# A change to a kernel

A Trainium2 kernel in raw Bass. Each change is traced through the code before it is run; then its result is given, and at the end why.

## The inputs

From the reference program:

~~~python
D_MODEL = 1024
BATCH = 1
SEQ = 512
DEPTH = 2
DEC_BATCH = 8
DEC_SEQ = 16
PAST_LEN = 256
CHUNK = 64
N_EVEN = (DEPTH + 1) // 2
N_ODD = DEPTH // 2
POOL_WINDOWS = (2, 4, 8, 16)
N_POOL_GROUPS = len(POOL_WINDOWS)
D_POOL = D_MODEL // 2
POOL_GROUP = D_POOL // N_POOL_GROUPS
POOL_HIST = max(POOL_WINDOWS) - 1
SG_CHUNK = 128
D_SG = D_MODEL // 2
SG_HEADS = 4
SG_HEAD = D_SG // SG_HEADS
D_IN_EVEN = D_POOL + 2 * D_SG
GLA_HEADS = 4
GLA_DK = D_MODEL // 2 // GLA_HEADS
GLA_DV = D_MODEL // GLA_HEADS
GLA_GATE_RANK = 16
GLA_TAU = 16.0
D_QK = GLA_HEADS * GLA_DK
D_V = GLA_HEADS * GLA_DV
D_IN_ODD = 2 * D_QK + 2 * D_V + GLA_GATE_RANK
D_FF = -(-8 * D_MODEL // (3 * 256)) * 256
EPS = 1e-6
kernel_name = "streaming_pool_sgmlp_gla_hybrid_step"
_drawn_inputs = setup_inputs
def setup_inputs(seed: int = 0) -> dict:
    key = jax.random.key(seed)
    ks = jax.random.split(key, 32)
    nrm = lambda k, shape, s: jax.random.normal(k, shape, jnp.float32) * s
    gain = lambda k, shape: 1.0 + 0.05 * jax.random.normal(k, shape, jnp.float32)
    return {
        'x_prompt': nrm(ks[0], (BATCH, SEQ, D_MODEL), 1.0),
        'x_sample': nrm(ks[1], (DEC_BATCH, DEC_SEQ, D_MODEL), 1.0),
        'state_pool': nrm(ks[2], (N_EVEN, DEC_BATCH, POOL_HIST, D_POOL), 1.0),
        'state_gla': nrm(ks[3], (N_ODD, DEC_BATCH, GLA_HEADS, GLA_DK, GLA_DV), 1.0),
        'pre_mix_g': gain(ks[4], (DEPTH, D_MODEL)),
        'post_mix_g': gain(ks[5], (DEPTH, D_MODEL)),
        'pre_ffn_g': gain(ks[6], (DEPTH, D_MODEL)),
        'post_ffn_g': gain(ks[7], (DEPTH, D_MODEL)),
        'w_in_even': nrm(ks[8], (N_EVEN, D_MODEL, D_IN_EVEN), D_MODEL ** -0.5),
        'w_pool': nrm(ks[9], (N_EVEN, N_POOL_GROUPS, POOL_GROUP, POOL_GROUP), POOL_GROUP ** -0.5),
        'pool_scale': 1.0 + 0.1 * jax.random.normal(ks[10], (N_EVEN, D_POOL), jnp.float32),
        'ln_v_g': gain(ks[11], (N_EVEN, D_SG)),
        'ln_v_b': nrm(ks[12], (N_EVEN, D_SG), 0.02),
        'w_s': nrm(ks[13], (N_EVEN, SG_HEADS, SG_CHUNK, SG_CHUNK), SG_CHUNK ** -0.5),
        'b_s': 1.0 + 0.1 * jax.random.normal(ks[14], (N_EVEN, SG_HEADS, SG_CHUNK), jnp.float32),
        'w_out_even': nrm(ks[15], (N_EVEN, D_POOL + D_SG, D_MODEL), (D_POOL + D_SG) ** -0.5),
        'w_in_odd': nrm(ks[16], (N_ODD, D_MODEL, D_IN_ODD), D_MODEL ** -0.5),
        'w_gate2': nrm(ks[17], (N_ODD, GLA_GATE_RANK, D_QK), GLA_GATE_RANK ** -0.5),
        'b_gate': 1.0 + 0.1 * jax.random.normal(ks[18], (N_ODD, D_QK), jnp.float32),
        'g_onorm': gain(ks[19], (N_ODD, D_V)),
        'w_out_odd': nrm(ks[20], (N_ODD, D_V, D_MODEL), D_V ** -0.5),
        'w_ffn_gate': nrm(ks[21], (DEPTH, D_MODEL, D_FF), D_MODEL ** -0.5),
        'w_ffn_up': nrm(ks[22], (DEPTH, D_MODEL, D_FF), D_MODEL ** -0.5),
        'w_ffn_down': nrm(ks[23], (DEPTH, D_FF, D_MODEL), D_FF ** -0.5),
    }
def setup_inputs(seed=0):
    import zlib
    import numpy as np
    out = dict(_drawn_inputs(seed))
    spreads = {}
    factors = {'ln_v_b': 2.879}
    for name, (base, spread) in spreads.items():
        noise = np.random.default_rng([zlib.crc32(name.encode()), seed]).standard_normal(out[name].shape)
        drawn = base * np.exp(spread * noise) if base else spread * noise
        out[name] = __import__('jax').numpy.asarray(drawn.astype(out[name].dtype))
    for name, factor in factors.items():
        out[name] = (out[name] * factor).astype(out[name].dtype)
    return out
~~~

## The kernel

This version passes the check below. Parts that the changes do not touch are left out, as marked.

~~~python
from contextlib import ExitStack
import concourse.bass as bass
import numpy as np
from concourse import mybir
F32 = mybir.dt.float32
F32R = mybir.dt.float32r
U32 = mybir.dt.uint32
ACT = mybir.ActivationFunctionType
ALU = mybir.AluOpType
P = 128
D = 1024
KB = D // P
PROMPT, STREAMS, STEP = 512, 8, 16
T = PROMPT + STREAMS * STEP
TT = T // P
HALF = T // 2
# ... lines 17 to 19 left out
SG = 512
HEADS, DK, DV = 4, 128, 256
TAU = 16.0
CHUNK = 64
D_FF = 2816
UW = 2 * P
PAIRS = D_FF // UW
# ... lines 27 to 33 stand in the diff
for _pairs, _part in zip(BEFORE, PARTS):
    for _p in _pairs:
        FF_UNIT[_p] = 2 * len(FF_UNIT) + sum(n for _, n in FF_DOWN)
    FF_DOWN.append((2 * len(FF_UNIT) + sum(n for _, n in FF_DOWN), len(_part)))
# ... lines 38 to 47 left out
for _n, (_u, _units) in enumerate(FF_DOWN):
# ... lines 49 to 60 left out
    before = sum(p > pairs[-1] for pairs in BEFORE) * 4 if layer == 0 else 0
# ... lines 62 to 78 left out
SO_NORMED = [_NORMS.index(("kv", h)) + 1 for h in range(HEADS)]
O_NORMED = [_NORMS.index(("norm", t)) + 1 for t in range(PROMPT // P)]
TURNS = [tuple(n) for what, *n in CORE if what == "turn"]
def before(step, kind):
    return sum(what == kind for what, *_ in CORE[:CORE.index(step)])
def encoder(nc, a):
    with ExitStack() as ctx:
        base, end = nc.sbuf_base, nc.sbuf_usable_end
        base = (base + 63) // 64 * 64
        def at(name, offset, shape, dt=F32, parts=P):
            size = 4 * int(np.prod(shape))
            assert base + offset + size <= end, (name, base + offset + size, end)
            return nc.alloc_sbuf_tensor_at(name, [parts, *shape], dt, offset=base + offset)
        K20, K10, K5 = 20480, 10240, 5120
        o_x, o_xh, o_xl, o_y, o_hh, o_hl = (i * K20 for i in range(6))
# ... lines 94 to 99 left out
        o_gate = o_diag + 2560
        o_up = o_gate + K5
        o_late = o_up + K5
        o_const = o_late + K10
        x = at("x", o_x, [KB, T])
        xh = at("xh", o_xh, [KB, T], F32R)
        xl = at("xl", o_xl, [KB, T], F32R)
        y = at("y", o_y, [KB, T])
        hh = at("hh", o_hh, [4, T], F32R)
        hl = at("hl", o_hh + K10, [4, T], F32R)
# ... lines 110 to 112 left out
        rs = at("rs", o_rs, [T])
        sq = at("sq", o_sq, [2, T])
        acc = at("acc", o_acc, [2, T])
        gate = at("gate", o_gate, [2, T])
        up = at("up", o_up, [2, T])
# ... lines 118 to 122 left out
        xq = at("xq", o_x, [KB, T], F32R)
# ... lines 124 to 126 left out
        B11 = frames_block(4, o_late)
# ... lines 128 to 134 left out
        tri = cst[:, P:4 * P].rearrange("p (m t) -> p m t", m=3)
# ... lines 136 to 138 left out
        gains = at("gains", o_const + 2880, [ROWS])
        small = at("small", o_const + 3200, [130])
        elast = at("elast", o_const + 3744, [HEADS, 2 * STREAMS])
# ... lines 142 to 145 left out
        bend = small[:, 110:126]
        uT = at("uT", o_y, [4, T])
        v = at("v", o_y + K10, [TT, SG])
        xin = at("xin", o_y, [TT, D])
        junk = at("junk", o_hl + 6016, [D])
        xg = at("xg", o_hl + 6016 + 4 * D, [4, 4, P])
        AW = 16 + PROMPT + STREAMS * 32
# ... lines 153 to 157 left out
        wsT = at("wsT", o_late, [2, 4, P])
        wpool = at("wpool", o_late + 4096, [4, P])
        lng = at("lng", o_late + 6144, [SG])
        lnb = at("lnb", o_late + 8192, [SG])
        gv = at("gv", o_y, [TT, SG])
        zb = at("zb", o_y + K10, [2, T])
        bs = at("bs", o_gate + 4096, [2, 4 * P])
        hist = at("hist", o_sq, [SG])
        a_last = at("a_last", o_sq + 2048, [4, P])
        wsn = at("wsn", o_acc, [2, 4, P])
        a_out = at("a_out", o_acc, [2, SG])
# ... lines 169 to 185 stand in the diff
        att = at("att", o_sq, [3, 4 * P])
        qm = at("qm", o_sq + 6144, [HEADS, 2, P])
        S = [at("S0", o_gate, [HEADS, DV]), at("S1", o_gate + 4096, [HEADS, DV]), at("S2", o_x + 16384, [HEADS, DV])]
        km = (kend[:, 4], at("km_odd", o_diag, [SG])[:])
        yF = at("yF", o_y, [TT, D])
        xF = at("xF", o_xh, [TT, D])
        gF = at("gF", o_late, [D])
        yg = at("yg", o_xl, [TT, D])
        ps = ctx.enter_context(nc.psum_tensor("ps", [P, 8, 512], F32))
        flat = ps[:].rearrange("p b n -> p (b n)")
        def sem(name):
            return ctx.enter_context(nc.semaphore(name))
        w_loaded = [sem("w_loaded0"), sem("w_loaded1")]
        w_hi, w_lo, w_used = sem("w_hi"), sem("w_lo"), sem("w_used")
        acc_empty = sem("acc_empty")
# ... lines 201 to 223 left out
        silu_done, hid_done, hid_hi, hid_lo = sem("silu_done"), sem("hid_done"), sem("hid_hi"), sem("hid_lo")
        x_spilled, x_back, xn_done = sem("x_spilled"), sem("x_back"), sem("xn_done")
        t_sums, b_hi, b_ready = sem("t_sums"), sem("b_hi"), sem("b_ready")
        s_sums, raw_hi = sem("s_sums"), sem("raw_hi")
# ... lines 228 to 237 stand in the diff
        att_full, att_done, kv_full, s_done = sem("att_full"), sem("att_done"), sem("kv_full"), sem("s_done")
        o_full, skv_full, ss_done = sem("o_full"), sem("skv_full"), sem("ss_done")
        so_full, o_squared, o_ms, o_rstd, o_normed = (sem(n) for n in ("so_full", "o_squared", "o_ms", "o_rstd", "o_normed"))
        r_full_piece, r_scaled, r_silu, gated = (sem(n) for n in ("r_full_piece", "r_scaled", "r_silu", "gated"))
# ... lines 242 to 245 left out
        right_full, left_full = sem("right_full"), sem("left_full")
        y_gained, tile_ms, tile_rstd = sem("y_gained"), sem("tile_ms"), sem("tile_rstd")
        first_scaled, first_ready = sem("first_scaled"), sem("first_ready")
        out_ready, stores = sem("out_ready"), sem("stores")
# ... lines 250 to 256 stand in the diff
        SCORES_BANK, TURN_BANK, O_BANK, KV_BANK = 2, 3, 4, 6
        PRE0 = 0
        X0 = [(i, t) for i in range(2) for t in range(TT)]
# ... lines 260 to 269 left out
        def mixed_k(mv_, k):
            return mv_[0][:, k, 0:T] if k < 4 else mv_[1][:, k, :]
# ... lines 272 to 276 left out
        BOUNDS = (
            dict(n=0, gp=POST_MIX, gq=PRE_FFN, g=G_FF0, x=X_FF0, u=U_FF0),
            dict(n=1, gp=POST_FFN, gq=PRE_MIX + 8, g=G_QK, x=X_IN1, u=U_QK),
            dict(n=2, gp=POST_MIX + 8, gq=PRE_FFN + 8, g=G_FF1, x=X_FF1, u=U_FF1),
# ... lines 281 to 297 left out
        def span(b, n=T):
            return flat[:, 512 * b:512 * b + n]
        def halved(t):
            return t.rearrange("p (h n) -> p h n", h=2)
        def two(t, k):
            return t[:, bass.ds(k, 2), :].rearrange("p m (h n) -> p m h n", h=2)
        def rs_twice():
            return halved(rs[:]).unsqueeze(1).broadcast_to([P, 2, 2, HALF])
        def tile(t):
            return slice(t * P, (t + 1) * P)
# ... lines 308 to 357 left out
        def gain(row):
            return gains[:, row:row + 1]
# ... lines 360 to 373 left out
        def _(sp):
# ... lines 375 to 381 left out
            def load_ffn(layer):
                for n, part in enumerate(PARTS):
# ... lines 384 to 395 left out
            sp.dma_start(rows[0:ROWS, :], a["rows"]).then_inc(rows_loads, 16)
# ... lines 397 to 405 left out
            load(U_V + 1, a["w_in_even"][0, SG:, 4 * UW:], wait=False)
# ... lines 407 to 423 left out
            for sem_ in states_out:
                sp.wait_ge(sem_, 16 * HEADS // 2)
# ... lines 426 to 429 left out
            for t in range(TT):
                dst = a["y_prompt"][0, tile(t), :] if t < 4 else a["y_sample"].rearrange("b s d -> (b s) d")
                if t == TT - 1:
                    sp.wait_ge(out_ready, t + 1)
                    sp.dma_start(dst[:, 0:SG], yF[:, t, 0:SG]).then_inc(stores, 16)
# ... lines 435 to 440 left out
            for sem_ in states_out:
                sp.wait_ge(sem_, 16 * HEADS // 2)
            sp.wait_ge(prompt_out, 16)
        @block.tensor
        def _(pe):
# ... lines 446 to 739 left out
            pe.transpose(ps[:, 0, 0:ROWS], rows[0:ROWS, :], ident[0:ROWS, 0:ROWS]).then_inc(rows_full, 1)
# ... lines 741 to 749 left out
            vh, vl = views(U_V, 4, SG, 0, SG)
# ... lines 751 to 798 left out
            def pooled_products(i):
                gr, b = YA[i]
                pe.wait_ge(pooled_done, 2 * i + 2)
                pe.matmul(span(b)[:, 0:PROMPT], wpool[:, gr, :], winB[:, gr, 16:16 + PROMPT], start=True, stop=True)
                pe.matmul(span(b)[:, PROMPT:T], wpool[:, gr, :],
                          winB[:, gr, 16 + PROMPT:].rearrange("p (b s) -> p b s", s=32)[:, :, 16:], start=True, stop=True).then_inc(ya_full, 1)
            def gate_products(i):
                for h in range(2):
                    for t in range(TT):
                        last = pe.matmul(span(0, 2 * T)[:, T * h:T * (h + 1)][:, tile(t)], v[:, t, tile(2 * i + h)], wsT[:, int(t == 4), 2 * i + h, :], start=True, stop=True)
# ... lines 809 to 834 left out
            for gr in range(4):
                pe.transpose(ps[0:HIST, 4, tile(gr)], winA[:, gr, 1 + PROMPT:16 + PROMPT], ident)
# ... lines 837 to 871 left out
            pe.wait_ge(acc_empty, G_QKS[1] - 1)
            for m in range(2):
                if m == 1:
                    spread(pre_norm(1), norm_banks(G_QK)[2])
                for h in range(2):
                    last = part(views(U_QKS[1]), banks4(G_QKS[1]), xh, xl, m, h, range(KB), KB)
# ... lines 878 to 899 stand in the diff
                b = KT_BANK[h]
                if h < 3:
                    pe.wait_ge(vv_done, (5, 8, 10)[h])
# ... lines 903 to 906 left out
                for t in range(TT):
                    last = pe.transpose(span(b)[:, tile(t)], cum[:, h, tile(t)], ident)
                last.then_inc(kt_full, 1)
            def scores(t):
                if t == 4:
                    pe.wait_ge(kt_done, HEADS)
                    pe.wait_ge(km_done, HEADS)
                else:
                    pe.wait_ge(att_done, t + 1)
                for h in range(HEADS):
                    last = pe.matmul(ps[:, SCORES_BANK, tile(h)], qk[:, 4 + h, tile(t)], qk[:, h, tile(t)], start=True, stop=True)
                last.then_inc(att_full, 1)
            def kv_free(step):
                if before(step, "kv"):
                    pe.wait_ge(ss_done, 4 * before(step, "kv"))
                if before(step, "kvp"):
                    pe.wait_ge(s_done, before(step, "kvp"))
# ... lines 924 to 950 left out
            def keys_values(t, p):
# ... lines 952 to 954 left out
                for h in (2 * p, 2 * p + 1):
                    for odd in range(2):
                        rows_ = slice(CHUNK * odd, CHUNK * odd + CHUNK)
# ... lines 958 to 960 left out
            def frames_out(t):
                pe.wait_ge(att_done, t + 2)
                pe.wait_ge(o_normed, O_NORMED[t] - 1)
                for h in range(HEADS):
                    pe.matmul(span(O_BANK, D)[:, h * DV:(h + 1) * DV], att[:, t % 2, tile(h)], vv[:, t, h * DV:(h + 1) * DV],
                              start=(h % 2 == 0), stop=False, skip_group_check=True)
                pe.wait_ge(s_mid, 2 * t + 2)
                for h in range(HEADS):
                    for odd in range(2):
                        c = 2 * t + odd
                        out = span(O_BANK, D)[CHUNK * odd:CHUNK * odd + CHUNK, h * DV:(h + 1) * DV]
                        last = pe.matmul(out, qk[:, h, c * CHUNK:(c + 1) * CHUNK], state(c)[:, h, :], start=False, stop=True, skip_group_check=True)
                last.then_inc(o_full, 1)
            def r_piece(n):
                u, (m, h) = U_R + n // 4, divmod(n % 4, 2)
                if n < 2:
                    pe.wait_ge(vv_done, TT + n + 1)
# ... lines 978 to 981 left out
                for k in range(KB):
                    for i, (w, mv_) in enumerate(((vh, xh), (vh, xl), (vl, xh))):
# ... lines 984 to 1014 left out
            pe.wait_ge(o_normed, HEADS + 4)
# ... lines 1016 to 1026 left out
        def _(dve):
            steps = [0]
            def step(ins, n=1):
                steps[0] += n
                ins.then_inc(dve_step, 1)
                dve.wait_ge(dve_step, steps[0])
# ... lines 1033 to 1049 left out
            def norm_diag(n, r, eyes, out):
                dve.wait_ge(rstd_done, n + 1)
                shape = list(out.shape)
                dve.tensor_tensor(out, eyes.unsqueeze(1).broadcast_to(shape), r.unsqueeze(2).broadcast_to(shape), ALU.mult).then_inc(diag_done, 1)
# ... lines 1054 to 1061 left out
            def x_lo(B, i):
                dve.wait_ge(xh_done, B["x"] + i + 1)
                dve.scalar_tensor_tensor(half(xl, i), half(x, i), gain(B["gq"] + i % KB), f32(half(xh, i)), ALU.mult, ALU.subtract).then_inc(xl_done, 1)
# ... lines 1065 to 1289 left out
            def y_tile(t, cols, add, bank):
                dst = yF[:, t, cols]
                src = ps[:, bank, 0:cols.stop - cols.start]
                ins = dve.tensor_tensor(dst, dst, src, ALU.add) if add else dve.tensor_copy(dst, src)
# ... lines 1294 to 1371 left out
            dve.tensor_copy(gains[:], ps[:, 0, 0:ROWS]).then_inc(rows_done, 1)
# ... lines 1373 to 1376 left out
            def x0_gained(j):
# ... lines 1378 to 1381 left out
                dve.tensor_tensor(xg[:, j % 4], x0_half(j), gains[:, k:k + 4].unsqueeze(2).broadcast_to([P, 4, P]), ALU.mult).then_inc(xg_done, 1)
            def v0_low(n, wait, done):
                dve.wait_ge(wait, 1)
                cols = slice(2 * SG * n, 2 * SG * (n + 1))
# ... lines 1386 to 1405 left out
            def v_stats(t):
                m = mv[:, 2 * (t % 2):2 * (t % 2) + 2]
                dve.wait_ge(v_gelu, t + 1)
                step(dve.bn_stats(bn6, gv[:, t, :]))
                step(dve.bn_aggr(m, bn6))
                dve.tensor_scalar(vms[:, t % 2:t % 2 + 1], m[:, 1:2], EPS, None, ALU.add).then_inc(vms_done, 1)
            dve.wait_ge(small_loads, 16 * SMALL_LOADS)
            dve.tensor_copy(bs[:, 1, :].rearrange("p (h b s) -> p h b s", h=4, s=STEP),
                            bs[:, 0, :].rearrange("p (h t) -> p h t", h=4)[:, :, 0:STEP].unsqueeze(2).broadcast_to([P, 4, STREAMS, STEP]))
# ... lines 1415 to 1426 left out
            dve.tensor_copy(winA[:, :, 16 + PROMPT:].rearrange("p g (b s) -> p g b s", s=32)[:, :, :, 1:16],
                            ps[:, 5, :].rearrange("p (g n) -> p g n", g=4)[:, :, 0:STREAMS * HIST].rearrange("p g (b s) -> p g b s", s=HIST)).then_inc(hist_done, 1)
            for n in range(2):
                dve.wait_ge(ws_full, n + 1)
                dve.tensor_tensor(wsT[:, n], ps[:, 6 + n, :].rearrange("p (h t) -> p h t", h=4),
                                  tri[:, 2 * n:2 * n + 1, :].broadcast_to([P, 4, P]), ALU.mult).then_inc(ws_done, 1)
            dve.wait_ge(rs_done, 1)
            stream_r = rs[:, PROMPT:].rearrange("p (b s) -> p b s", s=STEP)
            def a_frames(i):
                dve.wait_ge(w_used, used(U_AU + i))
                src, g0, n = banks4(i), 2 - 2 * i, PROMPT - HALF
                out = winA[:, g0:g0 + 2, :]
                dve.tensor_tensor(out[:, :, 16:16 + HALF], src[:, :, 0, :], rs[:, 0:HALF].unsqueeze(1).broadcast_to([P, 2, HALF]), ALU.mult)
                dve.tensor_tensor(out[:, :, 16 + HALF:16 + PROMPT], src[:, :, 1, 0:n],
                                  rs[:, HALF:PROMPT].unsqueeze(1).broadcast_to([P, 2, n]), ALU.mult)
                for m in range(2):
                    last = dve.tensor_tensor(out[:, m, 16 + PROMPT:].rearrange("p (b s) -> p b s", s=32)[:, :, 16:],
                                             src[:, m, 1, n:].rearrange("p (b s) -> p b s", s=STEP), stream_r, ALU.mult)
                last.then_inc(acc_empty, 1)
            def pooled(gr):
                s, out, own, r = (winB, winC)[gr % 2][:, gr, :], winB[:, gr, :], winA[:, gr, :], 1.0 / WINDOWS[gr]
                dve.scalar_tensor_tensor(out[:, 16:16 + PROMPT], s[:, 16:16 + PROMPT], r, own[:, 16:16 + PROMPT], ALU.mult, ALU.subtract).then_inc(pooled_done, 1)
                s, out, own = (t_[:, 16 + PROMPT:].rearrange("p (b s) -> p b s", s=32)[:, :, 16:] for t_ in (s, out, own))
                dve.scalar_tensor_tensor(out, s, r, own, ALU.mult, ALU.subtract).then_inc(pooled_done, 1)
            def ya_low(i):
                gr, b = YA[i]
                dve.wait_ge(xh_done, X_OUT0 + i + 1)
                dve.scalar_tensor_tensor(yal[:, gr, 0:T], span(b), gain(POOL_SCALE + gr), f32(yah[:, gr, 0:T]), ALU.mult, ALU.subtract).then_inc(xl_done, 1)
            def biased(i, out):
                n = P * TT
                src = span(0, 2 * T).rearrange("p (h t n) -> p h t n", h=2, n=P)
# ... lines 1458 to 1460 left out
                dve.tensor_tensor(out[:, :, 0:4, :], src[:, :, 0:4, :], each.unsqueeze(2).broadcast_to([P, 2, 4, P]), ALU.add)
# ... lines 1462 to 1482 left out
            yb_sums = span(0, 2 * T).rearrange("p (h n) -> p h n", h=2)
            step(biased(0, yb_sums))
# ... lines 1485 to 1499 left out
            for j, u in enumerate(U_QKS):
                if j:
                    scaled(two(qk, 2 * j), u, G_QKS[j])
                    if j != 1:
                        lo(u + 2)
                else:
                    dve.wait_ge(acc_empty, G_QK + 1)
                    dve.tensor_tensor(two(qk, 0), two(qk, 0), rs_twice(), ALU.mult)
                    dve.wait_ge(w_used, used(U_G))
# ... lines 1509 to 1525 stand in the diff
                prompt = c[:, 0:PROMPT].rearrange("p (c s) -> p c s", s=CHUNK)
                each = c[:, PROMPT:].rearrange("p (b s) -> p b s", s=STEP)
                dve.tensor_copy(ends[:, 0, :].unsqueeze(2), prompt[:, :, CHUNK - 1:])
                dve.tensor_copy(ends[:, 1, :].unsqueeze(2), each[:, :, STEP - 1:]).then_inc(bend_done, 1)
                dve.wait_ge(bend_done, h + 1)
                dve.wait_ge(exps_done, h + 1)
                dve.tensor_tensor(prompt, ends[:, 0, :].unsqueeze(2).broadcast_to([P, 8, CHUNK]), prompt, ALU.subtract)
                dve.tensor_tensor(each, ends[:, 1, :].unsqueeze(2).broadcast_to([P, 8, STEP]), each, ALU.subtract).then_inc(dist_done, 1)
                dve.scalar_tensor_tensor(qk[:, h, :], qk[:, h, :], DK ** -0.5, eq[:], ALU.mult, ALU.mult)
                dve.wait_ge(dist_exp, h + 1)
                dve.tensor_tensor(c, c, qk[:, 4 + h, :], ALU.mult)
                dve.tensor_tensor(qk[:, 4 + h, :], qk[:, 4 + h, :], ek[:], ALU.mult).then_inc(head_done, 1)
# ... lines 1538 to 1540 left out
            def masked(n, slot, mask):
                dve.wait_ge(att_full, n + 1)
                dve.copy_predicated(att[:, slot, :].rearrange("p (h t) -> p h t", h=HEADS),
                                    tri[:, mask:mask + 1, :].bitcast(U32).broadcast_to([P, HEADS, P]),
                                    ps[:, SCORES_BANK, :].rearrange("p (h t) -> p h t", h=HEADS)).then_inc(att_done, 1)
            def normed(t, heads):
# ... lines 1547 to 1553 left out
                for h in heads:
                    src = span(O_BANK, D)[:, h * DV:(h + 1) * DV] if len(heads) > 1 else ps[:, SO_BANK[h % 2], 0:DV]
# ... lines 1556 to 1561 left out
            for what, *n in CORE:
                if what == "ends":
                    h, = n
                    dve.wait_ge(kt_full, h + 1)
                    for i in range(2):
                        last = dve.tensor_scalar(km[i][:, tile(h)], span(KT_BANK[h])[:, tile(4)], par[:, i:i + 1], None, ALU.mult)
# ... lines 1568 to 1578 left out
                elif what == "kv":
# ... lines 1580 to 1582 left out
                    for q in (2 * i, 2 * i + 1):
                        dve.wait_ge(skv_full, 4 * h + q + 1)
                        for odd in range(2):
                            b = 2 * q + odd
                            dve.scalar_tensor_tensor(Ss[:, h % 2, b, :], Ss[:, h % 2, b, :], elast[:, h, STREAMS + b:STREAMS + b + 1],
# ... lines 1588 to 1590 left out
                elif what == "kvp":
# ... lines 1592 to 1598 left out
                    for odd in range(2):
# ... lines 1600 to 1602 left out
                        for h in (2 * p, 2 * p + 1):
                            last = dve.scalar_tensor_tensor(state(c + 1)[:, h, :], state(c)[:, h, :], elast[:, h, c:c + 1],
# ... lines 1605 to 1608 left out
                elif what == "norm":
                    normed(n[0], list(range(HEADS)))
# ... lines 1611 to 1621 left out
                elif what == "gate":
# ... lines 1623 to 1625 left out
                    dve.scalar_tensor_tensor(rg[:, k, :], qk[:, k, :], gain(O_NORM + k), rg[:, k, :], ALU.mult, ALU.mult).then_inc(gated, 1)
# ... lines 1627 to 1635 left out
        def _(act):
# ... lines 1637 to 1640 left out
            def hi(u):
                hi_wait(u)
                act.activation(wsh[:, u % 2, :], flat_stage(u), ACT.Copy).then_inc(w_hi, 1)
            def hi_first(u):
                hi_wait(u)
                act.activation(wsh[:, u % 2, 0:2 * SG], flat_stage(u)[:, 0:2 * SG], ACT.Copy)
            def hi_second(u):
                act.activation(wsh[:, u % 2, 2 * SG:], flat_stage(u)[:, 2 * SG:], ACT.Copy).then_inc(w_hi, 1)
            def raw_first(u):
                hi_wait(u)
                act.activation(wbh[u % 2][:, 0:2, :].rearrange("p b (k c) -> p (b k) c", c=P),
                               flat_stage(u).rearrange("p (k c) -> p k c", c=UW)[:, :, 0:P], ACT.Copy)
            def raw_second(u):
                act.activation(of_four(wbh[u % 2][:, 2, :]), blocks(u)[3], ACT.Copy).then_inc(raw_hi, 1)
# ... lines 1655 to 1657 left out
            def sums_second(u, n):
                act.wait_ge(s_sums, 4 * n + 4)
                act.activation(wsh[:, u % 2, 2 * SG:], wsum[:, 2:4, :].rearrange("p i c -> p (i c)"), ACT.Copy).then_inc(w_hi, 1)
# ... lines 1661 to 1678 left out
            def hi_ahead(B):
# ... lines 1680 to 1682 left out
                act.activation(dst, src, ACT.Copy).then_inc(w_hi if B["n"] == 1 else ahead_hi, 1)
            def rs_copy(n, b):
                act.wait_ge(r_full, n + 1)
                act.activation(halved(rs[:]), ps[:, b:b + 2, 0:HALF], ACT.Copy).then_inc(rs_done, 1)
            def boundary(B, u):
                n, squared = B["n"], 0
                for i in range(PIECES):
                    wait_x_added(act, n, i)
                    act.activation(half(xh, i), half(x, i), ACT.Copy, scale=gain(B["gq"] + i % KB)).then_inc(xh_done, 1)
# ... lines 1692 to 1706 left out
                if n == 1:
                    act.wait_ge(w_used, used(u))
                    act.activation(two(qk, 0), banks4(G_QK), ACT.Copy).then_inc(acc_empty, 1)
                    hi(u + 2)
                else:
                    act.activation(wh[:, (u + 1) % 2, :, P:], blocks_of(u + 1, 1), ACT.Copy).then_inc(w_hi, 1)
# ... lines 1713 to 1715 left out
                    act.activation(two(gate, 0), banks4(B["g"]), ACT.Copy).then_inc(acc_empty, 1)
                    hi(u + 2)
                rs_copy(pre_norm(n), norm_banks(B["g"])[2] if n == 1 else first_banks(B))
            def product_out(dst, g, i, n, full):
                act.wait_ge(prod_full, 6 * n + full)
                act.activation(dst, acc_bank(g, i), ACT.Copy).then_inc(prod_out, 1)
# ... lines 1722 to 1737 left out
            def hid_high(layer, p):
                i = SLOT[p]
                act.activation(hh[:, 2 * i:2 * i + 2, :], up[:], ACT.Copy).then_inc(hid_hi, 1)
            def frames_hi(b, src):
                act.activation(b[0], src, ACT.Copy).then_inc(b_hi, 1)
# ... lines 1743 to 1808 left out
            def first_columns(t):
                act.wait_ge(tile_rstd, t + 1)
                act.wait_ge(y_gained, t + 1)
                act.activation(yF[:, t, 0:UW], yg[:, t, 0:UW], ACT.Copy, scale=rstd[:, t:t + 1]).then_inc(first_scaled, 1)
            def last_ffn():
# ... lines 1814 to 1822 left out
                def x_copy(t):
                    act.wait_ge(xF_full, t + 1)
                    act.activation(xF[:, t, :], span(tile_bank(1, 0), D), ACT.Copy).then_inc(xF_done, 1)
# ... lines 1826 to 1845 left out
                act.dma_start(a["y_sample"].rearrange("b s d -> (b s) d")[:, SG:], yF[:, 4, SG:]).then_inc(stores, 16)
            for t in range(2):
                act.dma_start(xin[:, t, 0:SG], a["x_prompt"][0, tile(t), 0:SG]).then_inc(x_load[t], 16)
            act.wait_ge(x_load[0], 16)
            act.dma_start(stage[:, 0, 2 * SG:].rearrange("p (k c) -> p k c", c=SG),
                          a["w_in_even"][0, 2 * P:4 * P, 4 * UW:].rearrange("(k p) c -> p k c", p=P)).then_inc(v1_load, 16)
            def x0_high(j):
                act.wait_ge(xg_done, j + 1)
                act.activation(x0_frames(xh, j), xg[:, j % 4], ACT.Copy).then_inc(x0_hi, 1)
            def x0_copy(j):
                act.wait_ge(x0_full, j + 1)
                act.activation(x0_frames(x, j), x0_half(j), ACT.Copy).then_inc(x0_done, 1)
            def v0_high(n, wait, done):
                act.wait_ge(wait, 16)
                cols = slice(2 * SG * n, 2 * SG * (n + 1))
                act.activation(wsh[:, 0, cols], stage[:, 0, cols], ACT.Copy).then_inc(done, 1)
# ... lines 1862 to 1882 left out
            for t in range(TT):
# ... lines 1884 to 1887 left out
                act.activation(gv[:, t, :], ps[:, t, :], ACT.Gelu_apprx_tanh, scale=rpre[:, t:t + 1]).then_inc(v_gelu, 1)
                if t == 3:
                    rs_copy(PRE0, 6)
            def ya_high(i):
                gr, b = YA[i]
                act.wait_ge(ya_full, i + 1)
                act.activation(yah[:, gr, 0:T], span(b), ACT.Copy, scale=gain(POOL_SCALE + gr)).then_inc(xh_done, 1)
# ... lines 1895 to 1897 left out
            def yb_high(i):
                act.wait_ge(yb_done, i + 1)
                act.activation(xh[:, 4 + 2 * i:6 + 2 * i, :], uT[:, 2 * i:2 * i + 2, :], ACT.Copy).then_inc(yb_hi, 1)
# ... lines 1901 to 1907 left out
            act.activation(a_last[:].rearrange("p g (b s) -> p g b s", s=STEP),
                           winA[:, :, 16 + PROMPT:].rearrange("p g (b s) -> p g b s", s=32)[:, :, :, 16:], ACT.Copy).then_inc(a_last_done, 1)
            act.wait_ge(last_a_full, 1)
            act.activation(a_out[0:HIST, 0, :], ps[0:HIST, 4, :], ACT.Copy).then_inc(last_a_done, 1)
            act.activation(a_out[:, 1, :], ps[:, 5, :], ACT.Copy).then_inc(last_a_done, 1)
# ... lines 1913 to 1916 left out
            for b in range(STREAMS):
                act.dma_start(a["pool_sample"][0, b], a_out[b * STEP + 1:(b + 1) * STEP, 1, :]).then_inc(mixer_stores, 16)
# ... lines 1919 to 1927 left out
            act.wait_ge(mixer_stores, 16 * MIXER_STORES)
            y_units(BOUNDS[0], [U_OUT0 + m + 2 for m in range(3)])
            boundary(BOUNDS[0], U_FF0)
# ... lines 1931 to 1956 stand in the diff
                        act.wait_ge(vv_full, 4 * p + t + 1)
                    else:
                        act.wait_ge(w_used, used(U_VV + 2 * p + 1))
                    act.activation(vv[:, t, p * 512:(p + 1) * 512], ps[:, b, :], ACT.Copy, scale=rpre[:, t:t + 1]).then_inc(vv_done, 1)
# ... lines 1961 to 1970 left out
            for what, *n in CORE:
                if what == "ends":
                    h, = n
                    act.wait_ge(kt_full, h + 1)
                    act.activation(kend[:, 0:4, tile(h)], span(KT_BANK[h])[:, 0:PROMPT].rearrange("p (t n) -> p t n", n=P), ACT.Copy).then_inc(kt_done, 1)
# ... lines 1976 to 1987 left out
                elif what == "turn":
                    t, i = n
                    act.wait_ge(o_turned, TURNS.index((t, i)) + 1)
                    act.activation(qk[:, 4 * i:4 * i + 4, tile(t)], ps[:, turn_bank(t, i), :].rearrange("p (k n) -> p k n", n=P), ACT.Copy).then_inc(o_back, 1)
                elif what == "gate":
                    k, = n
                    act.wait_ge(gated, k + 1)
                    act.activation(oh[:, k, :], rg[:, k, :], ACT.Copy).then_inc(xh_done, 1)
                elif what in ("out", "o"):
# ... lines 1997 to 1999 left out
                    else:
                        heads, t = range(HEADS), n[0]
                        act.wait_ge(o_full, n[0] + 1)
                    for h in heads:
                        src = ps[:, SO_BANK[h % 2], 0:DV] if what == "out" else span(O_BANK, D)[:, h * DV:(h + 1) * DV]
# ... lines 2005 to 2013 left out
        def _(pool):
            steps = [0]
            def step(ins):
                steps[0] += 1
                ins.then_inc(pool_step, 1)
                pool.wait_ge(pool_step, steps[0])
# ... lines 2020 to 2041 left out
            pool.memset(winA[:, :, 16 + PROMPT:].rearrange("p g (b s) -> p g b s", s=32)[:, :, :, 0:1], 0.0).then_inc(zeroed, 1)
# ... lines 2043 to 2048 left out
            for b in range(STREAMS):
                pool.dma_start(wsn[b * STEP:(b + 1) * STEP, 1, :, b * STEP:(b + 1) * STEP], w_s[0:STEP, :, 0:STEP]).then_inc(small_loads, 16)
            pool.dma_start(bs[:, 0, :], a["b_s"][0].rearrange("h t -> (h t)").partition_broadcast(P)).then_inc(small_loads, 16)
            pool.dma_start(wpool[:], a["w_pool"][0].rearrange("g c d -> c g d")).then_inc(small_loads, 16)
            pool.dma_start(lng[:], a["ln_v_g"][0].partition_broadcast(P)).then_inc(small_loads, 16)
            pool.dma_start(lnb[:], a["ln_v_b"][0].partition_broadcast(P)).then_inc(small_loads, 16)
# ... lines 2055 to 2065 left out
            for i in range(2):
                g0 = 2 - 2 * i
                pool.wait_ge(acc_empty, i + 1)
                for n, (src, dst) in enumerate(((winA, winB), (winB, winC), (winC, winB), (winB, winC))[0:g0 + 2]):
                    w, s0, first = 1 << n, (2 << n) - 1, max(n, g0)
                    step(pool.tensor_tensor(dst[:, first:g0 + 2, s0:], src[:, first:g0 + 2, s0:], src[:, first:g0 + 2, s0 - w:AW - w], ALU.add))
# ... lines 2072 to 2100 left out
                    for j in range(int(p == PLAIN), 2):
                        weight_sums(layer, p, j)
                pool.wait_ge(w_used, used(last_gate_up(layer)))
            ffn(BOUNDS[0], 0)
# ... lines 2105 to 2116 stand in the diff
            pool.wait_ge(head_done, HEADS)
            pool.memset(att[:], 0.0).then_inc(cleared, 1)
            step(pool.memset(qm[:], 0.0))
            q4 = qk[:, 0:HEADS, tile(4)].rearrange("p h (q two s) -> p h q two s", two=2, s=STEP)
            m4 = qm[:].rearrange("p h o (q two s) -> p h o q two s", two=2, s=STEP)
            for n in range(2):
                for h in range(HEADS):
                    last = pool.tensor_copy(m4[:, h, n, :, n, :], q4[:, h, :, n, :])
            last.then_inc(cleared, 1)
            pool.wait_ge(kt_full, HEADS)
            pool.memset(state(0)[:], 0.0).then_inc(cleared, 1)
            norms = 0
            for what, *n in CORE:
# ... lines 2130 to 2132 left out
                c0, heads = (16 + n[0], 1) if what == "kv" else (4 * n[0], HEADS)
# ... lines 2134 to 2146 left out
            pool.dma_start(gF[:], a["post_ffn_g"][1].partition_broadcast(P)).then_inc(gain_load, 16)
# ... lines 2148 to 2162 left out
def constants():
    s, t = np.indices((P, P))
    masks = [(s <= t) & (s // n == t // n) for n in (P, CHUNK, STEP)]
    frames = np.arange(16)
    fix = [w / np.minimum(w, frames + 1) for w in WINDOWS]
# ... lines 2168 to 2173 stand in the diff
    "sg_v_sample": (1, STREAMS, STEP, SG),
    "gla_prompt": (1, 1, HEADS, DK, DV), "gla_sample": (1, STREAMS, HEADS, DK, DV),
}
def kernel(**inputs):
    import concourse.bacc as bacc
    from concourse.bass_utils import run_bass_kernel_spmd
# ... lines 2180 to 2186 stand in the diff
    aps["x_spill"] = nc.dram_tensor("x_spill", (P, KB * T), F32, kind="Internal").ap()
    encoder(nc, aps)
    r = run_bass_kernel_spmd(nc, [arrays], core_ids=[0])
    return tuple(r.results[0][name] for name in _OUTS)
~~~

## The check

Each version is built for the chip and then run in the instruction-level simulator with its race detector on. The run must end, and the outputs must be finite and agree with the reference within bounds. A version can fail by a data race, a semaphore race, a deadlock, NaN or inf, wrong values, a read of memory that it has not written, or a refusal by the build. The simulator fills memory that was never written with NaN and refuses most reads of bytes that still belong to an earlier tile.

## Change 1, to the kernel above

~~~diff
--- before.py
+++ after.py
@@ -27,7 +27,7 @@
 PLAIN = 2
 PARTS = ((0, 1), (2, 3), (4, 5), (6, 7), (8,), (9, 10))
 CONSTS = 4 * P + 66
-PRE_MIX, POST_MIX, PRE_FFN, POST_FFN, POOL_SCALE, O_NORM, ROWS = 0, 16, 32, 48, 64, 68, 76
+PRE_MIX, POST_MIX, PRE_FFN, POST_FFN, POOL_SCALE, O_NORM, B_GATE, ROWS = 0, 16, 32, 48, 64, 68, 76, 80
 BEFORE = ((0, 1), (2, 3), (4, 5), (6, 7), (8, 9), (10,))
 SLOT = (0, 1, 0, 1, 0, 1, 0, 1, 0, 1, 0)
 FF_UNIT, FF_DOWN = {}, []
@@ -169,17 +169,17 @@
         rows = at("rows", o_diag, [P])
         qk = at("qk", o_hh, [8, T])
         vv = at("vv", o_hl, [TT, D])
-        la = at("la", o_y, [TT, SG])
+        la = at("la", o_y, [HEADS, T])
         Ss = at("Ss", o_x, [2, STREAMS, DV])
         rg = at("rg", o_y, [KB, T])
         oh = at("oh", o_hh, [KB, T], F32R)
         ol = at("ol", o_hl, [KB, T], F32R)
         o_sq_junk = at("o_sq_junk", o_gate + 8192, [DV])
-        lmin = at("lmin", o_gate, [TT, SG])
+        lmin = at("lmin", o_gate, [HEADS, T])
         cum = at("cum", o_gate, [HEADS, T])
         zf = at("zf", o_diag, [T])
         w2 = at("w2", o_late, [SG])
-        bg = at("bg", o_late + 2048, [SG])
+        going = at("going", o_late + 2048, [T])
         kend = at("kend", o_late, [TT, SG])
         eq = at("eq", o_sq, [T])
         ek = at("ek", o_sq + 2560, [T])
@@ -228,10 +228,10 @@
         prod_full, prod_out, c_done = sem("prod_full"), sem("prod_out"), sem("c_done")
         w2_zeroed, gate_loads = sem("w2_zeroed"), sem("gate_loads")
         vv_full, vv_done = sem("vv_full"), sem("vv_done")
-        gate_full, gx_done, gabs_done, gln_done, la_done = (sem(n) for n in ("gate_full", "gx_done", "gabs_done", "gln_done", "la_done"))
+        gate_full, gmin_done, gabs_done, gln_done, la_done = (sem(n) for n in ("gate_full", "gmin_done", "gabs_done", "gln_done", "la_done"))
         states_in = [sem("states_in0"), sem("states_in1")]
         states_out = [sem("states_out0"), sem("states_out1")]
-        cum_full, cum_done, bend_done, exps_done = sem("cum_full"), sem("cum_done"), sem("bend_done"), sem("exps_done")
+        cum_done, bend_done, exps_done = sem("cum_done"), sem("bend_done"), sem("exps_done")
         dist_done, dist_exp, head_done = sem("dist_done"), sem("dist_exp"), sem("head_done")
         s_mid = sem("s_mid")
         kt_full, kt_done, km_done, cleared = (sem(n) for n in ("kt_full", "kt_done", "km_done", "cleared"))
@@ -250,7 +250,7 @@
         SMALL_LOADS = 1 + 2 + STREAMS + 4
         MIXER_STORES = 1 + STREAMS + 1
         U_QKS = (U_QK, U_QK + 2, U_QK + 3, U_QK + 4)
-        GATE_BANKS = (6, 7, 4, 5, 0)
+        GATE_BANKS = (4, 6, 0, 2)
         G_QKS = (G_QK, G_QK + 2, G_QK + 3, G_QK + 4)
         KT_BANK = (4, 2, 6, 4)
         SO_BANK = (3, 4)
@@ -878,22 +878,19 @@
             last.then_inc(w_used, 1)
             pe.wait_ge(acc_empty, G_G + 1)
             pe.wait_ge(gate_loads, 32)
-            for t, b in enumerate(GATE_BANKS):
-                if t == 4:
+            for h, b in enumerate(GATE_BANKS):
+                if h == 2:
                     pe.wait_ge(acc_empty, G_QKS[1] + 1)
-                pe.matmul(ps[:, b, :], zf[:, tile(t)], w2[:], start=True, stop=True).then_inc(gate_full, 1)
-            pe.wait_ge(gx_done, 4)
+                for i in range(2):
+                    last = pe.matmul(ps[:, b + i, 0:HALF], w2[:, tile(h)], zf[:, i * HALF:(i + 1) * HALF], start=True, stop=True)
+                last.then_inc(gate_full, 1)
+            pe.wait_ge(gabs_done, 2)
             unit(U_QKS[2], G_QKS[2], xh, xl)
-            pe.wait_ge(gx_done, TT)
+            pe.wait_ge(gabs_done, HEADS)
             unit(U_QKS[3], G_QKS[3], xh, xl)
-            pe.wait_ge(la_done, 1)
-            for h, b in enumerate((4, 6, 0, 2)):
-                pe.wait_ge(acc_empty, G_QKS[2 if h < 2 else 3] + 1)
-                for t in range(TT):
-                    last = pe.matmul(span(b)[:, tile(t)], la[:, t, tile(h)], tri[:, 1 if t < 4 else 2, :], start=True, stop=True)
-                last.then_inc(cum_full, 1)
-            for p, (banks, waits) in enumerate((((4, 5, 6, 7, 2), [(cum_done, 1), (cum_done, 1), (cum_done, 2), (cum_done, 2), (cum_done, 4)]),
-                                                ((0, 1, 3, 6, 7), [(cum_done, 3), (cum_done, 3), (cum_done, 4), (vv_done, 3), (vv_done, 4)]))):
+            qk_out = [(acc_empty, G_QKS[2] + 1), (acc_empty, G_QKS[3] + 1)]
+            for p, (banks, waits) in enumerate((((4, 5, 6, 7, 2), [qk_out[0]] * 4 + [qk_out[1]]),
+                                                ((0, 1, 3, 6, 7), [qk_out[1]] * 3 + [(vv_done, 3), (vv_done, 4)]))):
                 frames_unit(U_VV + 2 * p, banks, 0, wait=lambda t: pe.wait_ge(*waits[t]))
                 frames_unit(U_VV + 2 * p + 1, banks, 1, event=vv_full)
             def ends(h):
@@ -1509,17 +1506,17 @@
                     dve.tensor_tensor(halved(zf[:]), banks4(G_G)[:, 0], halved(rs[:]), ALU.mult).then_inc(acc_empty, 1)
                     lo(U_G + 2)
                 if j == 1:
-                    for t, b in enumerate(GATE_BANKS):
-                        dve.wait_ge(gate_full, t + 1)
-                        dve.tensor_tensor(la[:, t, :], ps[:, b, :], bg[:], ALU.add).then_inc(gx_done, 1)
-                    dve.wait_ge(gx_done, TT)
-                    step(dve.tensor_scalar(lmin[:], la[:], 0.0, None, ALU.min))
-                    dve.scalar_tensor_tensor(la[:], lmin[:], -2.0, la[:], ALU.mult, ALU.add).then_inc(gabs_done, 1)
+                    for h, b in enumerate(GATE_BANKS):
+                        dve.wait_ge(gate_full, h + 1)
+                        dve.tensor_scalar(halved(lmin[:, h, :]), ps[:, b:b + 2, 0:HALF], gain(B_GATE + h), 0.0, ALU.add, ALU.min).then_inc(gmin_done, 1)
                     lo(u + 2)
                 if j == 2:
                     dve.wait_ge(gln_done, 1)
                     dve.tensor_tensor(la[:], lmin[:], la[:], ALU.subtract).then_inc(la_done, 1)
+            dve.wait_ge(gate_loads, 32)
             for h in range(HEADS):
+                dve.wait_ge(la_done, 1)
+                dve.tensor_tensor_scan(cum[:, h, :], going[:], la[:, h, :], 0.0, ALU.mult, ALU.add).then_inc(cum_done, 1)
                 dve.wait_ge(cum_done, h + 1)
                 ends = bend.rearrange("p (n c) -> p n c", n=2)
                 c = cum[:, h, :]
@@ -1931,26 +1928,26 @@
             ffn(BOUNDS[1])
             boundary(BOUNDS[1], U_QK)
             hi(U_QK + 3)
+            for h, b in enumerate(GATE_BANKS):
+                act.wait_ge(gmin_done, h + 1)
+                act.activation(halved(la[:, h, :]), ps[:, b:b + 2, 0:HALF], ACT.Abs, bias=gain(B_GATE + h)).then_inc(gabs_done, 1)
             hi(U_QK + 4)
-            act.wait_ge(gabs_done, 1)
+            act.wait_ge(gabs_done, HEADS)
             act.activation(la[:], la[:], ACT.Exp, scale=-1.0).then_inc(act_step, 1)
             act.wait_ge(act_step, 1)
             act.activation(la[:], la[:], ACT.Ln, bias=1.0).then_inc(gln_done, 1)
             hi(U_QK + 5)
             hi(U_QK + 6)
-            for h, b in enumerate((4, 6, 0, 2)):
-                act.wait_ge(cum_full, h + 1)
-                act.activation(cum[:, h, :], span(b), ACT.Copy, scale=1.0 / TAU).then_inc(cum_done, 1)
             def exps(h):
                 act.wait_ge(cum_done, h + 1)
                 if h:
                     act.wait_ge(head_done, h)
-                act.activation(eq[:], cum[:, h, :], ACT.Exp)
-                act.activation(ek[:], cum[:, h, :], ACT.Exp, scale=-1.0)
+                act.activation(eq[:], cum[:, h, :], ACT.Exp, scale=1.0 / TAU)
+                act.activation(ek[:], cum[:, h, :], ACT.Exp, scale=-1.0 / TAU)
                 act.wait_ge(bend_done, h + 1)
-                act.activation(elast[:, h, :], bend, ACT.Exp).then_inc(exps_done, 1)
+                act.activation(elast[:, h, :], bend, ACT.Exp, scale=1.0 / TAU).then_inc(exps_done, 1)
                 act.wait_ge(dist_done, h + 1)
-                act.activation(cum[:, h, :], cum[:, h, :], ACT.Exp).then_inc(dist_exp, 1)
+                act.activation(cum[:, h, :], cum[:, h, :], ACT.Exp, scale=1.0 / TAU).then_inc(dist_exp, 1)
             def v_copy(p, banks):
                 for t, b in enumerate(banks):
                     if t < 4:
@@ -2105,12 +2102,12 @@
             pool.memset(w2[:], 0.0).then_inc(w2_zeroed, 1)
             pool.wait_ge(w2_zeroed, 1)
             pool.dma_start(w2[P - 16:P, :], a["w_gate2"][0]).then_inc(gate_loads, 16)
-            pool.dma_start(bg[:], a["b_gate"][0].partition_broadcast(P)).then_inc(gate_loads, 16)
+            pool.dma_start(going[:], a["going"]).then_inc(gate_loads, 16)
             boundary(BOUNDS[1])
             spill(BOUNDS[1])
             def states_load(h):
                 pool.dma_start(Ss[:, h % 2], a["state_gla"][0, :, h].rearrange("b k v -> k b v")).then_inc(states_in[h % 2], 16)
-            pool.wait_ge(cum_full, HEADS)
+            pool.wait_ge(la_done, 1)
             pool.wait_ge(x_spilled, 16 * 2)
             states_load(0)
             states_load(1)
@@ -2168,6 +2165,10 @@
     odd = (np.arange(P) // STEP) % 2
     parts = [np.eye(P), *masks, np.broadcast_to(np.concatenate(fix), (P, 64)), np.stack([1 - odd, odd], 1)]
     return np.concatenate([np.asarray(x, np.float32) for x in parts], 1)
+def going():
+    t = np.arange(T)
+    starts = np.where(t < PROMPT, t % CHUNK, (t - PROMPT) % STEP) == 0
+    return np.ascontiguousarray(np.broadcast_to(np.where(starts, 0, 1).astype(np.float32), (P, T)))
 _OUTS = {
     "y_prompt": (1, PROMPT, D), "y_sample": (STREAMS, STEP, D),
     "pool_prompt": (1, 1, HIST, SG), "pool_sample": (1, STREAMS, HIST, SG),
@@ -2180,7 +2181,9 @@
     nc = bacc.Bacc("TRN2", target_bir_lowering=False, num_devices=1)
     arrays = {name: np.ascontiguousarray(x) for name, x in inputs.items()}
     arrays["consts"] = constants()
-    arrays["rows"] = np.concatenate([arrays[name].reshape(-1, P) for name in ("pre_mix_g", "post_mix_g", "pre_ffn_g", "post_ffn_g", "pool_scale", "g_onorm")])
+    arrays["rows"] = np.concatenate([arrays[name].reshape(-1, P) for name in ("pre_mix_g", "post_mix_g", "pre_ffn_g", "post_ffn_g", "pool_scale", "g_onorm", "b_gate")])
+    del arrays["b_gate"]
+    arrays["going"] = going()
     aps = {name: nc.dram_tensor(name, x.shape, mybir.dt.from_np(x.dtype), kind="ExternalInput").ap() for name, x in arrays.items()}
     for name, shape in _OUTS.items():
         aps[name] = nc.dram_tensor(name, shape, F32, kind="ExternalOutput").ap()
~~~

### Trace

1. Hunks in order.
 - Rows table: `B_GATE` = 76, `ROWS` = 80.
 - Buffers: `la` and `lmin` become `[HEADS, T]`; `bg` (2048 B) becomes `going` (2560 B) at `o_late + 2048`.
 - Semaphores: `gx_done` becomes `gmin_done`, and `cum_full` is removed.
 - `GATE_BANKS` = (4, 6, 0, 2).
 - TensorE: the gate product is transposed, the cum products are removed, and the `vv` waits are rewritten.
 - VectorE: min straight from PSUM, plus a scan for `cum`.
 - ScalarE: `Abs` from PSUM; the cum copy is removed; 1/TAU moves into the exps.
 - Pool: loads `going`; `states_load` waits on `la_done`.
 - Host: `going()` is added, `b_gate` joins `rows`, and `arrays["b_gate"]` is deleted.

2. Rows. `pre_mix_g` to `post_ffn_g` give 4*16 = 64 rows, `pool_scale` 4 (68), `g_onorm` 8 (76), `b_gate` 512/128 = 4 (80). `gains` starts at `o_const + 2880` and takes 80*4 = 320 B, ending at 3200, exactly where `small` starts. The transpose `rows[0:ROWS, :]` with `ident[0:ROWS, 0:ROWS]` makes 80 columns in bank 0. Column 76 + h holds `b_gate` for the 128 channels of head h, one per partition, as needed.

3. Sizes. `la` and `lmin` are 4*640*4 = 10240 B, the same as 5*512*4. `cum` still shares `o_gate` with `lmin`. `going` covers `o_late` 2048 to 4608, where `bg` ended at 4096. The added 512 B belonged to `wpool` (4096 to 6144), last read in the layer 0 mixer, and after it to `B11` (from `o_late`), last read by the gate and up products of the layer 0 FFN. Pool has since waited `w_used` for `last_gate_up(layer)`, and TensorE matmuls complete in order, so those reads are over. `going` and `rows` are each both an SBUF name and a DRAM name; `rows` already had that form in the version that builds.

4. Gate product. Stationary `w2[:, tile(h)]` is [128, 128], moving `zf[:, i*320:(i+1)*320]` is [128, 320], and the output is 320 fp32 in bank b + i: one bank each. For h = 0 the banks are 4, 5; h = 1: 6, 7; h = 2: 0, 1; h = 3: 2, 3. Each bank gets its own start=True. Both loads share `gate_loads`, and the wait is for the full 32.

5. Are those banks free? The removed cum code tied 4 to 7 to `G_QKS[2]` and 0 to 3 to `G_QKS[3]`; the old gate code also took 6, 7, 4, 5 after `acc_empty, G_G + 1`. Now h = 0, 1 follow that same wait, and h = 2 has `pe.wait_ge(acc_empty, G_QKS[1] + 1)`, which frees 0 to 3. In the other direction, unit `U_QKS[2]` overwrites 4 to 7 after `gabs_done` 2. ScalarE reaches that only behind `gmin_done` 2, so both readers are finished. Unit `U_QKS[3]` overwrites 0 to 3 after `gabs_done` 4.

6. Can ScalarE and VectorE meet in one bank? PSUM faults even on read against read, by the Trainium skill's PSUM page. ScalarE waits `gmin_done, h + 1` before reading head h, while VectorE has moved to the next pair. No meeting.

7. Moved `Abs` loop: does it block the weight pipeline? ScalarE order is now `hi(U_QK+3)`, Abs 0 to 3, `hi(U_QK+4)`. Abs 3 needs `gate_full` 4, which needs the drain of `G_QKS[1]`, computed from unit U_QK+2. Its `hi` is in `boundary`, and its drain is VectorE's `scaled` at j = 1, ahead of the gmin loop. Unit U_QK+3 needs `hi(U_QK+3)` (before Abs) and `lo(U_G + 2)` (j = 0). Unit U_QK+4 needs `hi(U_QK+4)` after Abs and `lo(u + 2)` after gmin; neither needs that unit. At j = 2, VectorE's `lo` of U_QK+5 needs `hi(U_QK+5)`, behind Exp and Ln, which wait only on ScalarE's own counts. `hi(U_QK+6)` needs unit U_QK+4, already fed. No cycle.

8. Gate arithmetic. VectorE gives min(x + b, 0). ScalarE gives |x + b|, then exp(-|.|), then ln(1 + .). `la = lmin - la` is log-sigmoid, the same value as before. `gabs_done, HEADS` precedes the in-place Exp, and `act_step` separates Exp from Ln. `lmin` visibility to VectorE's own subtraction comes through `gln_done`, which follows `gmin_done` 4. Operands are legal: one PSUM input and a [P,1] fp32 scalar per instruction.

9. `la` is now first written by ScalarE at `o_y`. Is `y` still being read there? ScalarE ran `wait_x_added` for every piece in `boundary` before this. The additions of `y` to `x` are therefore complete, on Pool too; VectorE's later additions in `boundary`, which read the squares in `y`, are covered by `act.wait_ge(gmin_done, h + 1)`.

10. Scan. `going` is 0 at t % 64 == 0 in the prompt and at every 16th sample frame. With mult then add, state = going*state + la: t = 0 gives la0, t = 63 the chunk sum, t = 64 restarts at la64; at 512 and 528 it restarts as well. This matches the old masks 1 and 2. Both inputs start at partition 0, so no quadrant hang arises. `cum` overwrites `lmin` after `la_done`, whose instruction was the last reader. The scan waits `la_done` and `gate_loads` 32, and `cum_done` h + 1 is waited before `c` is read.

11. Scaling. `cum` is unscaled. `eq`, `ek`, `elast` and the distance exp all carry ±1/TAU. `bend` holds unscaled ends and is read only by that exp in printed lines. The distance subtraction is linear, so the factor commutes. Overwriting `cum` still waits `exps_done`.

12. `going` lives until the scan of head 3, while `kend[:, 1]` starts at `o_late + 2048`. Can ScalarE's kend write for head 0 come first? VectorE runs all four heads before its CORE. ScalarE's calls to `exps` sit in unprinted lines before its CORE loop; `exps(3)` waits `cum_done` 4, and the printed CORE branches show no `exps`. The wait before head 0's transpose is partly left out. Printed lines show no route for an early write, though this is the thinnest ordering.

13. Removed waits. `vv` banks 4 to 7 wait for `G_QKS[2] + 1`, and banks 2, 0, 1, 3 for `G_QKS[3] + 1`, the units last held there. Banks 6, 7 in the second pass wait `vv_done` 3, 4, the copies of t = 2, 3. Gate readers are covered by step 5.

14. `states_load` into `Ss` over `x`: `la_done` follows both VectorE's boundary work and, through `gln_done`, ScalarE's. The `x_spilled` wait remains. TensorE's earlier work is covered via `gate_full`. Closed.

15. Host side: `b_gate` is deleted only after it joins `rows`, its former reader is gone, and `a["going"]` is (128, 640), matching the tile.

16. No fault is found. The riskiest access is the scan's read of `going` under `kend`; it closes on `act.wait_ge(cum_done, h + 1)` in `exps`, provided those calls precede the core loop. Bank reuse closes on `pe.wait_ge(gabs_done, 2)` and `HEADS`. The forecast is a pass.

Verdict before the run: it passes the check (chance of passing: 84 in 100).

### Result

The version passed the check. It also gave the right result on a Trainium2 chip.

## Why change 1 passed

A near version failed with a data race:

~~~text
PsumBankConflict: PSUM bank conflict (core 0): Activation READ(ps) and the earlier DVE READ(ps) both use PSUM bank 4, partitions 0-31, and nothing orders them: the earlier instruction is DVE instruction #434 and engine Activation is only synchronized with DVE instructions through #431.
[cut]
~~~

From that version to this one:

~~~diff
--- before.py
+++ after.py
@@ -885,8 +885,6 @@
                     last = pe.matmul(ps[:, b + i, 0:HALF], w2[:, tile(h)], zf[:, i * HALF:(i + 1) * HALF], start=True, stop=True)
                 last.then_inc(gate_full, 1)
-            pe.wait_ge(gmin_done, 2)
             pe.wait_ge(gabs_done, 2)
             unit(U_QKS[2], G_QKS[2], xh, xl)
-            pe.wait_ge(gmin_done, HEADS)
             pe.wait_ge(gabs_done, HEADS)
             unit(U_QKS[3], G_QKS[3], xh, xl)
@@ -1932,5 +1930,5 @@
             hi(U_QK + 3)
             for h, b in enumerate(GATE_BANKS):
-                act.wait_ge(gate_full, h + 1)
+                act.wait_ge(gmin_done, h + 1)
                 act.activation(halved(la[:, h, :]), ps[:, b:b + 2, 0:HALF], ACT.Abs, bias=gain(B_GATE + h)).then_inc(gabs_done, 1)
             hi(U_QK + 4)
~~~

The easiest place to break was the pair of PSUM readers that the change creates. For each head, VectorE takes `tensor_scalar(..., ALU.add, ALU.min)` and ScalarE takes `ACT.Abs` from the same two banks `ps[:, b:b + 2, 0:HALF]`. The Trainium skill's PSUM page counts two engines reading one bank and quadrant at once as a collision.

The line that keeps it right is `act.wait_ge(gmin_done, h + 1)`. ScalarE reads head h only after VectorE has finished it, while VectorE's next head uses other banks, since `GATE_BANKS = (4, 6, 0, 2)` with b and b + 1 are disjoint pairs.

The near version waited `gate_full, h + 1` there, which orders ScalarE only after the matmul. Its message names an Activation read and a DVE read of `ps`, bank 4, partitions 0-31, with nothing ordering them. The message gives DVE #434 but no source line; among the gate reads only head 0's `Abs` and `tensor_scalar` use bank 4, and the only wait that the repair strengthens orders exactly these two.

The same wait makes `gabs_done` cover both readers. So `pe.wait_ge(gabs_done, 2)` and `pe.wait_ge(gabs_done, HEADS)` suffice before the later units overwrite the banks, and the two `gmin_done` waits on TensorE could go.

The trace in hindsight. The forecast was right. Step 6 decided it, with the read against read rule and the `gmin_done` wait; step 5 carried the same wait on to TensorE's bank reuse. One sentence is false: step 11 says that `bend` is read only by the `elast` exp in printed lines, but VectorE's two distance subtractions also read it, through `ends`. They need it unscaled, as `cum` is, so the conclusion of that step holds. Step 12 rested on left-out lines: the calls to `exps` and part of the waits in `ends` are not printed, so the order of the `going` reads before the `kend` writes was not shown. The simulator result settles that doubt for this version. Step 7 took the unprinted bodies of `scaled`, `lo` and `hi_wait` on their names; the run that ended settles that no deadlock arises there.

To carry over. When a change makes a second engine read a PSUM bank and quadrant that another engine also reads, check that one reader is ordered after the other, as here by a wait on its semaphore, and not only after the matmul, and that the wait guarding bank reuse then covers both.
